# A change to a kernel

A Trainium2 kernel in Tile. Each change is traced through the code before it is run; then its result is given, and at the end why.

## The inputs

From the reference program:

~~~python
D_MODEL = 1024
BATCH = 1
SEQ = 256
DEPTH = 2
DN_HEADS = 8
DN_DK = 128
DN_DV = 128
DN_CONV = 4
DN_CHUNK = 64
SB_HEADS = 8
SB_DH = 64
SB_BLOCK = 128
D_FF = 3584
N_EXPERTS = 8
TOP_K = 2
MOE_BLOCK = 128
EPS = 1e-6
N_DENSE = (DEPTH + 1) // 2
N_MOE = DEPTH // 2
N_BRANCH = 2
DN_QK = DN_HEADS * DN_DK
DN_V = DN_HEADS * DN_DV
SB_W = SB_HEADS * SB_DH
_WIDTHS = (2 * DN_QK + DN_V, DN_V, DN_HEADS, DN_HEADS, SB_W, SB_W, SB_W, N_BRANCH * D_MODEL)
IN_COLS = sum(_WIDTHS)
SPLIT_AT = tuple(int(s) for s in np.cumsum(_WIDTHS)[:-1])
kernel_name = "hybrid_deltanet_stickbreaking_moe_adaln"
_drawn_inputs = setup_inputs
def setup_inputs(seed: int = 0) -> dict:
    key = jax.random.key(seed)
    ks = jax.random.split(key, 26)
    f32 = jnp.float32
    def nrm(k, shape, scale):
        return jax.random.normal(k, shape, f32) * scale
    L = DEPTH
    dt = jnp.exp(jax.random.uniform(ks[9], (L, DN_HEADS), f32, math.log(1e-3), math.log(1e-1)))
    return {
        "x": nrm(ks[0], (BATCH, SEQ, D_MODEL), 1.0),
        "c": nrm(ks[1], (BATCH, D_MODEL), 1.0),
        "ada_w": nrm(ks[2], (L, D_MODEL, 6 * D_MODEL), 0.5 * D_MODEL ** -0.5),
        "ada_b": nrm(ks[3], (L, 6 * D_MODEL), 0.02),
        "norm_mix": 1.0 + nrm(ks[4], (L, D_MODEL), 0.05),
        "norm_ffn": 1.0 + nrm(ks[5], (L, D_MODEL), 0.05),
        "w_in": nrm(ks[6], (L, D_MODEL, IN_COLS), D_MODEL ** -0.5),
        "conv_w": nrm(ks[7], (L, DN_CONV, 2 * DN_QK + DN_V), DN_CONV ** -0.5),
        "dn_a_log": jnp.log(jax.random.uniform(ks[8], (L, DN_HEADS), f32, 1.0, 16.0)),
        "dn_dt_bias": dt + jnp.log(-jnp.expm1(-dt)),
        "dn_out_norm": 1.0 + nrm(ks[10], (L, DN_DV), 0.05),
        "w_up_dn": nrm(ks[11], (L, DN_V, D_MODEL), DN_V ** -0.5),
        "w_up_sb": nrm(ks[12], (L, SB_W, D_MODEL), SB_W ** -0.5),
        "w_out": nrm(ks[13], (L, D_MODEL, D_MODEL), D_MODEL ** -0.5),
        "ffn_w1": nrm(ks[14], (N_DENSE, D_MODEL, D_FF), D_MODEL ** -0.5),
        "ffn_w3": nrm(ks[15], (N_DENSE, D_MODEL, D_FF), D_MODEL ** -0.5),
        "ffn_w2": nrm(ks[16], (N_DENSE, D_FF, D_MODEL), D_FF ** -0.5),
        "router_w": nrm(ks[17], (N_MOE, D_MODEL, N_EXPERTS), D_MODEL ** -0.5),
        "router_b": nrm(ks[18], (N_MOE, N_EXPERTS), 0.01),
        "moe_w1": nrm(ks[19], (N_MOE, N_EXPERTS, D_MODEL, D_FF), D_MODEL ** -0.5),
        "moe_w3": nrm(ks[20], (N_MOE, N_EXPERTS, D_MODEL, D_FF), D_MODEL ** -0.5),
        "moe_w2": nrm(ks[21], (N_MOE, N_EXPERTS, D_FF, D_MODEL), D_FF ** -0.5),
        "final_norm": 1.0 + nrm(ks[22], (D_MODEL,), 0.05),
    }
def setup_inputs(seed=0):
    import zlib
    import numpy as np
    out = dict(_drawn_inputs(seed))
    spreads = {}
    factors = {'norm_mix': 2.989, 'dn_out_norm': 5.083, 'router_b': 32.734, 'norm_ffn': 4.529}
    for name, (base, spread) in spreads.items():
        noise = np.random.default_rng([zlib.crc32(name.encode()), seed]).standard_normal(out[name].shape)
        drawn = base * np.exp(spread * noise) if base else spread * noise
        out[name] = __import__('jax').numpy.asarray(drawn.astype(out[name].dtype))
    for name, factor in factors.items():
        out[name] = (out[name] * factor).astype(out[name].dtype)
    return out
~~~

## The kernel

This version passes the check below. Parts that the changes do not touch are left out, as marked.

~~~python
from collections import deque
from contextlib import ExitStack, contextmanager
from itertools import chain
import numpy as np
import concourse.bass as bass
import concourse.tile as tile
from concourse import mybir
from concourse._compat import with_exitstack
F32 = mybir.dt.float32
F32R = mybir.dt.float32r
BF16 = mybir.dt.bfloat16
I32 = mybir.dt.int32
U32 = mybir.dt.uint32
AF = mybir.ActivationFunctionType
ALU = mybir.AluOpType
AX = mybir.AxisListType
P = 128
S = 256
D = 1024
KC = D // P
H = 8
HP = H // 2
CH = 64
NCH = S // CH
DEPTH = 2
DFF = 3584
NE = 8
SBH = 8
SBD = 64
EPS = 1e-6
NEG = -1e30
C_K, C_V, C_Z, C_BA, C_SQ, C_SK, C_SV, C_GD, C_GS = 1024, 2048, 3072, 4096, 4112, 4624, 5136, 5648, 6672
CST = {}
def constants():
    cols, at = [], 0
    def put(name, a):
        nonlocal at
        CST[name] = (at, at + a.shape[1])
        at += a.shape[1]
        cols.append(a.astype(np.float32))
    p = np.arange(P)[:, None]
    j = np.arange(P)[None, :]
    c = p % CH
    e = np.arange(CH)[None, :]
    put("ident", p == j)
    put("t64", c <= e)
    put("sl", e < c)
    for k in range(6):
        put(f"m{k}", ((c >> (k + 1)) == (e >> (k + 1))) & ((c >> k) & 1 == 1) & ((e >> k) & 1 == 0))
    put("i64", c == e)
    put("tril", p >= j)
    put("before", p < j)
    put("iota", np.broadcast_to(j, (P, P)))
    CST["kept"] = (0, at)
    tri = np.where(p < j, 0.0, NEG)
    put("mask", np.concatenate([tri, np.zeros((P, P)), tri], axis=1))
    return np.ascontiguousarray(np.concatenate(cols, axis=1))
_CST = constants()
@with_exitstack
def trunk_kernel(
    ctx: ExitStack,
    tc: tile.TileContext,
    x_in, c_in, ada_w, ada_b, norm_mix, norm_ffn, w_in, conv_w, dn_a_log, dn_dt_bias, dn_out_norm,
    w_up_dn, w_up_sb, w_out, ffn_w1, ffn_w3, ffn_w2, router_w, router_b, moe_w1, moe_w3, moe_w2,
    final_norm, cst_in, out, tap=lambda name, ap: None, stop=None,
):
    nc = tc.nc
    V, A, G, T = nc.vector, nc.scalar, nc.gpsimd, nc.tensor
    pc = ctx.enter_context(tc.tile_pool(name="pc", bufs=1))
    pw = ctx.enter_context(tc.tile_pool(name="pw", bufs=1))
    fixed = dict(raw=3, hi=3, lo=3, sm=28)
    phase_m = dict(r8=4, r4=2, f8=6, f4=6, t2=6, i2=5, s2=4)
    banks_m = dict(g=2, s=2, a=3, v=1)
    phase_f = dict(raw2=3, hi2=3, lo2=3, r8=2, f4=4, t2=4, t2r=4)
    phase_b = dict(raw2=4, hi2=2, lo2=2, r4=6, f8=1, f4=2, t2=5, t2r=4, gt=2, xn=2, pe=2, pte=2)
    pools = dict(raw=pw, hi=pw, lo=pw, sm=pc)
    bufs = dict(fixed)
    uid = [0]
    def mk(tag, shape, dt=F32):
        uid[0] += 1
        import sys
        fr=sys._getframe(1)
        while fr.f_code.co_name in ('bank','sm'): fr=fr.f_back
        return pools[tag].tile(shape, dt, tag=tag, name=f"{tag}_{fr.f_code.co_name}{fr.f_lineno}_{uid[0]}", bufs=bufs[tag])
    turn = {}
    def ring(kind):
        own = bufs[kind + "2"] if kind + "2" in pools else 0
        i = turn.get(kind, 0)
        turn[kind] = (i + 1) % (bufs[kind] + own)
        return kind if i < bufs[kind] else kind + "2"
    @contextmanager
    def phase(name, tags, banks):
        with (
            tc.tile_pool(name=name, bufs=1, reuse_waits="tile") as pool,
            tc.tile_pool(name=name + "p", bufs=1, space=bass.MemoryType.PSUM, reuse_waits="tile") as pp,
        ):
            for t, n in tags.items():
                pools[t], bufs[t] = pool, n
            for t, n in banks.items():
                pools[t], bufs[t] = pp, n
            turn.clear()
            yield
        for t in tags:
            del pools[t]
    def bank(tag):
        return mk(tag, [P, 512])
    def sm(shape, dt=F32):
        n = int(np.prod(shape[1:]))
        t = mk("sm", [P, 16], dt)
        r = t[:, :n]
        if len(shape) == 3:
            r = r.rearrange("p (a b) -> p a b", b=shape[2])
        return r
    csil = pc.tile([P, KC], F32, tag="csil", name="csil")
    nc.scalar.dma_start(csil, c_in[0].rearrange("(k p) -> p k", p=P))
    A.activation(csil, csil, AF.Silu)
    kept = CST["kept"][1]
    cst = pc.tile([P, kept], F32, tag="cst", name="cst")
    nc.scalar.dma_start(cst, cst_in[:, 0:kept])
    C = {k: cst[:, a:b] for k, (a, b) in CST.items() if b <= kept}
    ident = C["ident"]
    ones = pc.tile([P, P], F32, tag="ones", name="ones")
    G.memset(ones, 1.0)
    identb = pc.tile([P, P], BF16, tag="identb", name="identb")
    maskb = pc.tile([P, 3 * P], BF16, tag="maskb", name="maskb")
    A.copy(identb, ident)
    x = pc.tile([P, 2, D], F32, tag="x", name="x")
    nc.scalar.dma_start(x, x_in[0].rearrange("(b p) d -> p b d", p=P))
    cols = [pc.tile([P, 80], F32, tag=f"cols{l}", name=f"cols{l}") for l in range(DEPTH)]
    convc = [pc.tile([P, 4, 24], F32, tag=f"conv{l}", name=f"conv{l}") for l in range(DEPTH)]
    hrow = pc.tile([P, 2, 2 * H], F32, tag="hrow", name="hrow")
    def setup(l):
        if l == 0:
            mask = mk("t2", [P, 512])[:, : 3 * P]
            nc.scalar.dma_start(mask, cst_in[:, kept : kept + 3 * P])
            A.copy(maskb, mask)
        rows = mk("t2", [P, 512])[:, :P]
        G.memset(rows, 0.0)
        nc.scalar.dma_start(rows[0:48, :], ada_b[l].rearrange("(r p) -> r p", p=P))
        nc.scalar.dma_start(rows[48:56, :], norm_mix[l].rearrange("(r p) -> r p", p=P))
        nc.scalar.dma_start(rows[56:64, :], norm_ffn[l].rearrange("(r p) -> r p", p=P))
        nc.scalar.dma_start(rows[64:65, :], dn_out_norm[l : l + 1, :])
        rows2 = mk("t2", [P, 512])[:, :P]
        G.memset(rows2, 0.0)
        nc.scalar.dma_start(rows2[0:96, :], conv_w[l].rearrange("j (r p) -> (j r) p", p=P))
        ps = bank("a")
        T.transpose(ps[:, 0:P], rows, ident)
        T.transpose(ps[:, P : 2 * P], rows2, ident)
        A.copy(cols[l], ps[:, 0:80])
        A.copy(convc[l], ps[:, P : P + 96].rearrange("p (j r) -> p j r", r=24))
        nc.scalar.dma_start(hrow[:, l, 0:H], dn_dt_bias[l : l + 1, :].partition_broadcast(P))
        nc.scalar.dma_start(hrow[:, l, H : 2 * H], dn_a_log[l : l + 1, :].partition_broadcast(P))
    modc = [pc.tile([P, 48], F32, tag=f"mod{l}", name=f"mod{l}") for l in range(DEPTH)]
    def ada_unit(l, m, acc, q):
        raw = mk("raw", [P, 2048])
        rv = raw.rearrange("p (k n) -> p k n", n=D)
        nc.sync.dma_start(
            rv, ada_w[l, 256 * q : 256 * q + 256, m * D : (m + 1) * D].rearrange("(k p) n -> p k n", p=P)
        )
        for k in range(2):
            s = csil[:, 2 * q + k : 2 * q + k + 1]
            if q == 0 and k == 0:
                V.tensor_scalar(acc, rv[:, k, :], s, None, ALU.mult)
            else:
                V.scalar_tensor_tensor(acc, rv[:, k, :], s, acc, ALU.mult, ALU.add)
    def ada_end(l, m, acc):
        ps = bank("a")
        for j in range(KC):
            T.matmul(ps[:, j : j + 1], acc[:, j * P : (j + 1) * P], ones[:, 0:1], start=True, stop=True)
        V.tensor_add(modc[l][:, m * KC : (m + 1) * KC], ps[:, 0:KC], cols[l][:, m * KC : (m + 1) * KC])
    ada_todo = []
    def ada_queue(l, mods):
        for m in mods:
            acc = []
            for q in range(4):
                def unit(l=l, m=m, q=q, acc=acc):
                    if q == 0:
                        acc.append(mk("f4", [P, D]))
                    ada_unit(l, m, acc[0], q)
                    if q == 3:
                        ada_end(l, m, acc[0])
                ada_todo.append(unit)
    def ada_tick(n=1):
        for _ in range(n):
            if ada_todo:
                ada_todo.pop(0)()
    awc = [pc.tile([P, 2, KC], F32, tag=f"aw{l}", name=f"aw{l}") for l in range(DEPTH)]
    def rsqrt(v, shape):
        n = int(np.prod(shape[1:]))
        y, a, b = sm([P, n]), sm([P, n]), sm([P, n])
        V.tensor_scalar(y.bitcast(I32), v.bitcast(I32), -0.5, 1597463007.0, ALU.mult, ALU.add)
        for _ in range(3):
            V.tensor_mul(a, y, y)
            V.scalar_tensor_tensor(b, a, -0.5, v, ALU.mult, ALU.mult)
            V.scalar_tensor_tensor(y, b, 1.5, y, ALU.add, ALU.mult)
        return y
    def load(src, kc, n):
        raw = mk(ring("raw"), [P, 2048])
        rv = raw[:, : kc * n].rearrange("p (k n) -> p k n", n=n)
        nc.sync.dma_start(rv, src)
        return rv
    def split(part, kc, n):
        hi = mk(ring("hi"), [P, 1024], F32R)
        lo = mk(ring("lo"), [P, 1024], F32R)
        hv = hi[:, : kc * n].rearrange("p (k n) -> p k n", n=n)
        lv = lo[:, : kc * n].rearrange("p (k n) -> p k n", n=n)
        A.copy(hv, part)
        V.tensor_sub(lv, part, hv.bitcast(F32))
        return hv, lv
    pieces = deque()
    def fill(n):
        for _ in range(n):
            while pieces and next(pieces[0], pieces) is pieces:
                pieces.popleft()
    def drain(gens):
        for g in gens:
            for _ in g:
                pass
    def until(g):
        while g in pieces:
            fill(1)
    def gemm_t(src, kc, n, act, each):
        xh, xl = act
        rv = load(src.rearrange("(k p) n -> p k n", p=P), kc, n)
        for b0 in range(n // 256):
            ps = bank("g")
            pv = ps.rearrange("p (b t) -> p b t", t=S)
            for b in range(2):
                cb = 2 * b0 + b
                hv, lv = split(rv[:, :, cb * P : (cb + 1) * P], kc, P)
                for k in range(kc):
                    T.matmul(pv[:, b, :], hv[:, k, :], xh[:, k, :], start=(k == 0), stop=False)
                for k in range(kc):
                    T.matmul(pv[:, b, :], hv[:, k, :], xl[:, k, :], start=False, stop=False)
                for k in range(kc):
                    T.matmul(pv[:, b, :], lv[:, k, :], xh[:, k, :], start=False, stop=(k == kc - 1))
                if b == 0:
                    yield
            each(b0, pv)
            yield
    def gemm_n(src, act, each):
        xh, xl = act
        rv = load(src.rearrange("(k p) n -> p k n", p=P), KC, 256)
        parts = [split(rv[:, 4 * q : 4 * q + 4, :], 4, 256) for q in range(2)]
        ps = bank("g")
        pv = ps.rearrange("p (b t) -> p b t", t=256)
        for b in range(2):
            w = slice(b * P, (b + 1) * P)
            for q, (hv, lv) in enumerate(parts):
                for i in range(4):
                    k = 4 * q + i
                    T.matmul(pv[:, b, :], xh[:, k, w], hv[:, i, :], start=(k == 0), stop=False)
                    T.matmul(pv[:, b, :], xl[:, k, w], hv[:, i, :], start=False, stop=False)
                for i in range(4):
                    k = 4 * q + i
                    T.matmul(pv[:, b, :], xh[:, k, w], lv[:, i, :], start=False, stop=(k == KC - 1))
            if b == 0:
                yield
        each(pv)
        yield
    ssp = pc.tile([P, 2, 4], F32, tag="ssp", name="ssp")
    def sumsq(b, w, part):
        junk = mk("t2", [P, 512])[:, : w.stop - w.start]
        A.activation(junk, x[:, b, w], AF.Square, accum_out=ssp[:, b, part : part + 1])
    def inv_rms(parts):
        v, y, t, h = sm([P, 2]), sm([P, 2]), sm([P, 2]), sm([P, 2])
        V.tensor_reduce(v, ssp[:, :, 0:parts], AX.X, ALU.add)
        V.tensor_scalar(v, v, 1.0 / D, EPS, ALU.mult, ALU.add)
        V.tensor_scalar(y.bitcast(I32), v.bitcast(I32), -0.5, 1597463007.0, ALU.mult, ALU.add)
        V.tensor_scalar(h, v, -0.5, None, ALU.mult)
        cols = [slice(b, b + 1) for b in range(2)]
        for _ in range(3):
            for c in cols:
                V.scalar_tensor_tensor(t[:, c], y[:, c], h[:, c], y[:, c], ALU.mult, ALU.mult)
            for c in cols:
                V.scalar_tensor_tensor(y[:, c], t[:, c], 1.5, y[:, c], ALU.add, ALU.mult)
        return y
    def unit_rows(parts):
        r = inv_rms(parts)
        xn = []
        for b in range(2):
            t = mk("f4", [P, D])
            V.tensor_scalar(t, x[:, b, :], r[:, b : b + 1], None, ALU.mult)
            xn.append(t)
        return xn
    def scales(l, first):
        m_sc, w0 = (1, 48) if first else (4, 56)
        aw = awc[l][:, 0 if first else 1]
        V.scalar_tensor_tensor(
            aw, modc[l][:, m_sc * KC : (m_sc + 1) * KC], 1.0, cols[l][:, w0 : w0 + KC], ALU.add, ALU.mult
        )
        return aw
    def normed(l, first, xn):
        scales(l, first)
        m_sh = 0 if first else 3
        hh = mk("r8", [P, KC, S], F32R)
        hl = mk("r8", [P, KC, S], F32R)
        for g in range(KC // 2):
            ps = bank("a")
            pv = ps.rearrange("p (k t) -> p k t", t=S)
            for k in range(2):
                for b in range(2):
                    kc = 2 * g + k
                    T.transpose(pv[:, k, b * P : (b + 1) * P], xn[b][:, kc * P : (kc + 1) * P], ident)
            h32 = mk("t2", [P, 512]).rearrange("p (k t) -> p k t", t=S)
            affine(hh[:, 2 * g : 2 * g + 2, :], hl[:, 2 * g : 2 * g + 2, :], h32, pv, l, 0 if first else 1, m_sh, 2 * g)
        return hh, hl
    def affine(hi, lo, h32, pv, l, i, m_sh, kc0):
        for k in range(2):
            aw = awc[l][:, i, kc0 + k : kc0 + k + 1]
            sh = modc[l][:, m_sh * KC + kc0 + k : m_sh * KC + kc0 + k + 1]
            A.activation(hi[:, k, :], pv[:, k, :], AF.Identity, bias=sh, scale=aw)
            V.tensor_scalar(h32[:, k, :], pv[:, k, :], aw, sh, ALU.mult, ALU.add)
        V.tensor_sub(lo, h32, hi.bitcast(F32))
    def narrow_weights(src, n):
        raw = mk("t2", [P, 512])[:, : KC * n].rearrange("p (k n) -> p k n", n=n)
        nc.scalar.dma_start(raw, src.rearrange("(k p) n -> p k n", p=P))
        w = mk(ring("hi"), [P, 1024], F32R)
        G.memset(w.bitcast(F32), 0.0)
        wv = w.rearrange("p (k n) -> p k n", n=P)
        A.copy(wv[:, :, 0:n], raw)
        V.tensor_sub(wv[:, :, n : 2 * n], raw, wv[:, :, 0:n].bitcast(F32))
        return wv
    def narrow(wv, n, act):
        ps = bank("a")
        for i, part in enumerate(act):
            for k in range(KC):
                T.matmul(ps[:, 0:S], wv[:, k, :], part[:, k, :], start=(i == 0 and k == 0), stop=(i == 1 and k == KC - 1))
        t = mk("t2", [P, 512])
        A.copy(t[0 : 2 * n, 0:S], ps[0 : 2 * n, 0:S])
        ps = bank("a")
        for b in range(2):
            T.transpose(ps[:, 2 * n * b : 2 * n * (b + 1)], t[0 : 2 * n, b * P : (b + 1) * P], ident[0 : 2 * n, 0 : 2 * n])
        return ps[:, 0 : 4 * n].rearrange("p (b h n) -> p b n h", b=2, h=2)
    def gate_rows(l, m):
        gt = mk("gt" if "gt" in pools else "f4", [P, D])
        for j in range(2):
            ps = bank("a")
            dg = mk("t2", [P, 4, P])
            V.tensor_tensor(
                dg, ident.unsqueeze(1).broadcast_to([P, 4, P]),
                modc[l][:, m * KC + 4 * j : m * KC + 4 * j + 4].unsqueeze(2).broadcast_to([P, 4, P]), ALU.mult,
            )
            T.matmul(ps, ones, dg.rearrange("p k n -> p (k n)"), start=True, stop=True)
            A.copy(gt[:, j * 512 : (j + 1) * 512], ps)
        return gt
    def mixer(l, act, wba, router=None):
        wl = w_in[l]
        ba = pc.tile([P, 2, 16], F32, tag="ba", name=f"ba{l}")
        V.tensor_reduce(ba, narrow(wba, 16, act), AX.X, ALU.add)
        bg = pc.tile([P, 2, 16], F32, tag="bg", name=f"bg{l}")
        e0, e1, e2 = sm([P, 2, H]), sm([P, 2, H]), sm([P, 2, H])
        A.activation(e0, ba[:, :, 0:H], AF.Exp, scale=-1.0)
        V.tensor_scalar(e0, e0, 1.0, None, ALU.add)
        V.reciprocal(bg[:, :, 0:H], e0)
        nega = sm([P, H])
        A.activation(nega, hrow[:, l, H : 2 * H], AF.Exp)
        V.tensor_tensor(e1, ba[:, :, H : 2 * H], hrow[:, l, 0:H].unsqueeze(1).broadcast_to([P, 2, H]), ALU.add)
        A.activation(e2, e1, AF.Abs)
        A.activation(e2, e2, AF.Exp, scale=-1.0)
        A.activation(e2, e2, AF.Ln, bias=1.0)
        V.scalar_tensor_tensor(e1, e1, 0.0, e2, ALU.max, ALU.add)
        V.scalar_tensor_tensor(
            bg[:, :, H : 2 * H], e1, -1.0, nega.unsqueeze(1).broadcast_to([P, 2, H]), ALU.mult, ALU.mult
        )
        hs = pc.tile([P, 6, HP, NCH], F32, tag="hs", name=f"hs{l}")
# ... lines 367 to 408 left out
        elast = pc.tile([P, NCH, H], F32, tag="elast", name=f"elast{l}")
# ... lines 410 to 423 left out
        def conv(pv, base, out):
# ... lines 425 to 430 left out
            for b in range(2):
                i = base + b
                for j in (2, 1, 0):
                    s = 3 - j
                    V.scalar_tensor_tensor(
                        dst[:, b, s:], src[:, b, : S - s], cw[:, j, i : i + 1], dst[:, b, s:], ALU.mult, ALU.add
                    )
            A.activation(
# ... lines 439 to 444 left out
        def natural(ct):
            ps = bank("v")
            pn = ps.rearrange("p (n d) -> p n d", d=P)
            for n in range(NCH):
                T.transpose(pn[:, n, :], ct[:, n].rearrange("p h c -> p (h c)"), ident)
            return pn
        def inv_norm(ct):
            sqr = mk("t2", [P, NCH, P])
            A.activation(sqr, ct.rearrange("p n h c -> p n (h c)"), AF.Square)
            ps = bank("s")
            for n in range(NCH):
                T.matmul(ps[:, n : n + 1], sqr[:, n, :], ones[:, 0:1], start=True, stop=True)
            v = sm([P, NCH])
            V.tensor_scalar(v, ps[:, 0:NCH], EPS, None, ALU.add)
            return rsqrt(v, [P, NCH])
        def on_k(p, pv):
            ct = mk("t2", [P, NCH, 2, CH])
            conv(pv, 8 + 2 * p, ct)
            rk = inv_norm(ct)
            pn = natural(ct)
            V.tensor_tensor(kn[:, p], pn, rk.unsqueeze(2).broadcast_to([P, NCH, P]), ALU.mult)
            ps = bank("v")
            for n in range(NCH):
                T.transpose(ps[:, n * P : (n + 1) * P], kn[:, p, n, :], ident)
            A.copy(kT[:, p].rearrange("p n h c -> p (n h c)"), ps)
        def on_q(p, pv):
            ct = qT[:, p]
            conv(pv, 2 * p, ct)
            rq = inv_norm(ct)
            V.tensor_scalar(rqs[:, p], rq, float(P**-0.5), None, ALU.mult)
        def on_v(p, pv):
            ct = mk("t2", [P, NCH, 2, CH])
            conv(pv, 16 + 2 * p, ct)
            pn = natural(ct)
            V.tensor_tensor(vb[:, p], pn, beta[:, p].unsqueeze(2).broadcast_to([P, NCH, P]), ALU.mult)
# ... lines 480 to 482 left out
        def proj(base, u, each):
            yield from gemm_t(wl[:, base + 256 * u : base + 256 * u + 256], KC, 256, act, lambda _, pv: each(u, pv))
        def z_unit(u):
            yield from proj(C_Z, u, lambda u, pv: A.activation(zs[:, 2 * u : 2 * u + 2, :], pv, AF.Silu))
            ada_tick()
        def sq_unit(u):
            if u == 0:
                late["sqk"] = mk("f8", [P, 8, S])
            yield from proj(
                C_SQ, u,
                lambda u, pv: A.activation(late["sqk"][:, 2 * u : 2 * u + 2, :], pv, AF.Copy, scale=SBD**-0.5),
            )
        def sk_unit(u):
            yield from proj(C_SK, u, lambda u, pv: A.copy(late["sqk"][:, 4 + 2 * u : 6 + 2 * u, :], pv))
        def sv_unit(u):
            yield from gemm_n(wl[:, C_SV + 256 * u : C_SV + 256 * u + 256], act,
                              lambda pv: A.copy(sv[:, :, 256 * u : 256 * u + 256], pv))
# ... lines 500 to 506 left out
        def inner(f, src, dec, dst):
            pv = bank("a").rearrange("p (i e) -> p i e", e=CH)
            for i in range(8):
                q, n = 2 * f + i // NCH, i % NCH
                for hp in range(2):
                    o = slice(hp * CH, hp * CH + CH)
                    T.matmul(pv[o, i, :], kT[:, q, n, hp, :], src[:, q, n, hp, :], start=True, stop=True)
            V.tensor_tensor(dst[:, 8 * f : 8 * f + 8], pv, dec[:, 8 * f : 8 * f + 8], ALU.mult)
        def inner_q():
            for f in range(2):
                inner(f, qT, du, qk)
                for p in (2 * f, 2 * f + 1):
                    V.tensor_tensor(qT[:, p], qT[:, p], er[:, p], ALU.mult)
                    V.tensor_tensor(kn[:, p], kn[:, p], egl[:, p].unsqueeze(2).broadcast_to([P, NCH, P]), ALU.mult)
                yield
# ... lines 522 to 524 left out
        def blocks(lhsT, rhs):
            pv = bank("a").rearrange("p (i e) -> p i e", e=CH)
            for i in range(8):
                for hp in range(2):
                    o = slice(hp * CH, hp * CH + CH)
                    T.matmul(pv[o, i, :], lhsT[o, i, :], rhs[o, i, :], start=True, stop=True)
            return pv
        def inverse(f):
            hf = slice(8 * f, 8 * f + 8)
# ... lines 534 to 557 left out
        def stick():
            sq, sk = late["sqk"][:, 0:4], late["sqk"][:, 4:8]
            rows = [slice(hp * SBD, hp * SBD + SBD) for hp in range(2)]
            for q0 in (0, 2):
# ... lines 562 to 584 left out
                for at, t in heads:
                    V.scalar_tensor_tensor(t, at, 0.0, t, ALU.max, ALU.add)
                yield
                for i, (at, t) in enumerate(heads):
# ... lines 589 to 606 left out
        def gs_unit(u):
            if u == 0:
                late["ms"] = mk("f8", [P, KC, S])
            yield from proj(
                C_GS, u, lambda u, pv: A.copy(late["ms"][:, 2 * u : 2 * u + 2, :], pv)
            )
            ada_tick()
        def gd_unit(u):
            if u == 0:
                late["gd"] = mk("f8", [P, KC, S])
            yield from proj(
                C_GD, u, lambda u, pv: A.activation(late["gd"][:, 2 * u : 2 * u + 2, :], pv, AF.Tanh, scale=0.5)
            )
            ada_tick()
        def up_sb_unit(u):
            def each(b0, pv):
                ms = late["ms"][:, 4 * u + 2 * b0 : 4 * u + 2 * b0 + 2, :]
                V.scalar_tensor_tensor(ms, ms, 1.0, pv, ALU.add, ALU.mult)
            yield from gemm_t(w_up_sb[l][:, 512 * u : 512 * u + 512], 4, 512, (oh, ol), each)
            ada_tick()
        def side():
            st, gs = stick(), chain.from_iterable(gs_unit(u) for u in range(4))
            for _ in st:
                yield
                if next(gs, gs) is not gs:
                    yield
            yield from gs
            for u in range(4):
                ms = late["ms"][:, 2 * u : 2 * u + 2, :]
                A.activation(ms, ms, AF.Tanh, scale=0.5)
# ... lines 637 to 658 left out
        for n in range(NCH):
# ... lines 660 to 694 left out
            ss, v, s2 = sm([P, HP]), sm([P, HP]), sm([P, HP])
            V.tensor_reduce(ss, sqr, AX.X, ALU.add)
            V.tensor_mul(s2, rqs[:, :, n], rqs[:, :, n])
            V.scalar_tensor_tensor(v, ss, 1.0 / P, s2, ALU.mult, ALU.mult)
            V.tensor_scalar(v, v, EPS, None, ALU.add)
            rr = rsqrt(v, [P, HP])
            V.tensor_mul(rr, rr, rqs[:, :, n])
# ... lines 702 to 708 left out
            V.scalar_tensor_tensor(
                of, pT.rearrange("p (h c) -> p h c", c=CH), cols[l][:, 64:65], zs[:, :, tw], ALU.mult, ALU.mult
            )
            A.copy(th[:, :, tw], of)
# ... lines 713 to 721 left out
        for u in range(4):
            def on_dn(_, pv, u=u):
                w = slice(2 * u, 2 * u + 2)
                V.scalar_tensor_tensor(gd[:, w, :], gd[:, w, :], 1.0, pv, ALU.add, ALU.mult)
                V.tensor_add(ms[:, w, :], ms[:, w, :], gd[:, w, :])
                A.activation(mh[:, w, :], ms[:, w, :], AF.Copy, scale=0.5)
                V.scalar_tensor_tensor(
                    ml[:, w, :], ms[:, w, :], 0.5, mh[:, w, :].bitcast(F32), ALU.mult, ALU.subtract
                )
            drain([gemm_t(w_up_dn[l][:, 256 * u : 256 * u + 256], KC, 256, (th, tl), on_dn)])
            ada_tick()
        tap(f"mh{l}", mh.bitcast(F32))
        for u in range(4):
            def on_out(pv, u=u):
                w = slice(256 * u, 256 * u + 256)
                t = mk("t2", [P, 2, 256])
                for b in range(2):
                    V.tensor_mul(t[:, b], pv[:, b], gt[:, w])
                for b in range(2):
                    V.tensor_add(x[:, b, w], x[:, b, w], t[:, b])
                    sumsq(b, w, u)
                if router:
                    router.columns(u)
            if router and u == 0:
                router.begin()
            drain([gemm_n(w_out[l][:, 256 * u : 256 * u + 256], (mh, ml), on_out)])
            ada_tick()
        tap(f"xm{l}", x)
    def ffn(l, j, act):
        gt = gate_rows(l, 5)
        acc = [[bank("a") for _ in range(2)] for _ in range(2)]
        NF = DFF // 256
        for f in range(NF):
# ... lines 755 to 759 left out
            def on3(_, pv):
                V.tensor_mul(sl, sl, pv)
                A.copy(gh, sl)
                V.tensor_sub(gl, sl, gh.bitcast(F32))
            drain([gemm_t(ffn_w3[j][:, w], KC, 256, act, on3)])
            rv = load(ffn_w2[j][w, :].rearrange("(k p) n -> p k n", p=P), 2, D)
            for k in range(2):
                hv, lv = split(rv[:, k : k + 1, :], 1, D)
                for b in range(2):
                    tw = slice(b * P, (b + 1) * P)
                    for nb in range(2):
                        nw = slice(512 * nb, 512 * nb + 512)
                        first, last = f == 0 and k == 0, f == NF - 1 and k == 1
                        T.matmul(acc[b][nb], gh[:, k, tw], hv[:, 0, nw], start=first, stop=False)
                        T.matmul(acc[b][nb], gh[:, k, tw], lv[:, 0, nw], start=False, stop=False)
                        T.matmul(acc[b][nb], gl[:, k, tw], hv[:, 0, nw], start=False, stop=last)
            ada_tick(2)
        for b in range(2):
            for nb in range(2):
                nw = slice(512 * nb, 512 * nb + 512)
                t = mk("t2", [P, 512])
                V.tensor_mul(t, acc[b][nb], gt[:, nw])
                V.tensor_add(x[:, b, nw], x[:, b, nw], t)
                sumsq(b, nw, nb)
        tap(f"xf{l}", x)
    rb = pc.tile([P, NE], F32, tag="rb", name="rb")
    rw = pc.tile([P, 2, KC, NE], F32, tag="rw", name="rw")
    rt = pc.tile([P, 6, 2, NE], F32, tag="rt", name="rt")
    class Router:
        def __init__(self, l, j):
            nc.scalar.dma_start(rb, router_b[j : j + 1, :].partition_broadcast(P))
            nc.scalar.dma_start(rw[:, 0], router_w[j].rearrange("(k p) n -> p k n", p=P))
            self.l = l
        def begin(self):
# ... lines 794 to 796 left out
            for k in range(KC):
                sh = modc[self.l][:, 3 * KC + k : 3 * KC + k + 1]
                T.matmul(ps[0:NE, 0:1], rw[:, 0, k, :], sh, start=(k == 0), stop=(k == KC - 1))
            c, dg = sm([P, 1]), sm([P, NE])
# ... lines 801 to 804 left out
            V.tensor_add(rb, rb, ps[:, 0:NE])
            self.acc = bank("s")
        def columns(self, g):
            ps = bank("a")
            pv = ps.rearrange("p (k t) -> p k t", t=S)
            for k in range(2):
                kc = 2 * g + k
                for b in range(2):
                    T.transpose(pv[:, k, b * P : (b + 1) * P], x[:, b, kc * P : (kc + 1) * P], ident)
            xt = mk("t2", [P, 512])
            A.copy(xt, ps)
            for k in range(2):
                T.matmul(
                    self.acc[0:NE, 0:S], rw[:, 1, 2 * g + k, :], xt[:, k * S : (k + 1) * S],
                    start=(g == 0 and k == 0), stop=(g == KC // 2 - 1 and k == 1),
                )
        def end(self, r):
            t = mk("t2", [P, 512])
            A.copy(t[0:NE, 0:S], self.acc[0:NE, 0:S])
            ps = bank("a")
            for b in range(2):
                T.transpose(ps[:, b * NE : (b + 1) * NE], t[0:NE, b * P : (b + 1) * P], ident[0:NE, 0:NE])
            for b in range(2):
                V.scalar_tensor_tensor(
                    rt[:, 0, b], ps[:, b * NE : (b + 1) * NE], r[:, b : b + 1], rb, ALU.mult, ALU.add
                )
    def route():
# ... lines 832 to 843 left out
        ps = bank("a")
# ... lines 845 to 850 left out
        den = sm([P, 2])
        V.tensor_reduce(den, wgt, AX.X, ALU.add)
        V.reciprocal(den, den)
        V.tensor_tensor(wgt, wgt, den.unsqueeze(2).broadcast_to([P, 2, 2]), ALU.mult)
        V.tensor_tensor(wt, eq, wgt[:, :, 0:1].broadcast_to([P, 2, NE]), ALU.mult)
        V.tensor_tensor(tmp, tmp, wgt[:, :, 1:2].broadcast_to([P, 2, NE]), ALU.mult)
        V.tensor_add(wt, wt, tmp)
        return oa, wt, pos
    def fullest(oa):
        ps = bank("a")
        T.matmul(ps[:, 0:NE], ones, oa[:, 0, :], start=True, stop=False)
        T.matmul(ps[:, 0:NE], ones, oa[:, 1, :], start=False, stop=True)
        most = pc.tile([P, 1], F32, tag="most", name="most")
        mosti = pc.tile([P, 1], I32, tag="mosti", name="mosti")
        V.tensor_reduce(most, ps[:, 0:NE], AX.X, ALU.max)
        V.tensor_copy(mosti, most)
        return mosti
    def experts(l, j, xnh, xnl, oa, wt, pos, fm, beside, gated, fold):
        pes = {}
        def gather(e0):
# ... lines 871 to 874 left out
                    V.tensor_scalar(
                        pe[:, b, e, :], C["iota"], pos[:, b, e0 + e : e0 + e + 1], oa[:, b, e0 + e : e0 + e + 1],
                        ALU.is_equal, ALU.mult,
                    )
            parts = [[mk("r4", [P, KC, P], F32R) for _ in range(2)] for _ in range(2)]
            for e in range(2):
                gath[e0 + e] = parts[e]
            for g in range(KC // 2):
                ps = bank("a")
                pv = ps.rearrange("p (k t) -> p k t", t=2 * P)
                for k in range(2):
                    kc = 2 * g + k
                    n = 0
                    for b in range(2):
                        for src in (xnh, xnl):
                            T.matmul(
                                pv[:, k, :], src[:, b, kc * P : (kc + 1) * P],
                                pe[:, b].rearrange("p e s -> p (e s)"),
                                start=(n == 0), stop=(n == 3),
                            )
                            n += 1
                h32 = mk("t2", [P, 512]).rearrange("p (k t) -> p k t", t=2 * P)
                k2 = slice(2 * g, 2 * g + 2)
                for k in range(2):
                    aw = awc[l][:, 1, 2 * g + k : 2 * g + k + 1]
                    sh = modc[l][:, 3 * KC + 2 * g + k : 3 * KC + 2 * g + k + 1]
                    A.activation(h32[:, k, :], pv[:, k, :], AF.Identity, bias=sh, scale=aw)
                for e in range(2):
                    gh, gl = parts[e]
                    t = h32[:, :, e * P : (e + 1) * P]
                    A.copy(gh[:, k2, :], t)
                    V.tensor_sub(gl[:, k2, :], t, gh[:, k2, :].bitcast(F32))
        def halves(src, kc, n):
            rv = load(src.rearrange("(k p) n -> p k n", p=P), kc, n)
            for i in range(2):
                yield split(rv[:, i * kc // 2 : (i + 1) * kc // 2, :], kc // 2, n)
        def up(wsrc, xh, xl):
            ps = bank("g")
            for u in range(2):
                for i, (hv, lv) in enumerate(halves(wsrc[512 * u : 512 * u + 512, :], 4, 512)):
                    k0 = 4 * u + 2 * i
                    for k in range(2):
                        T.matmul(ps, xh[:, k0 + k, :], hv[:, k, :], start=(k0 + k == 0), stop=False)
                        T.matmul(ps, xl[:, k0 + k, :], hv[:, k, :], start=False, stop=False)
                    for k in range(2):
                        T.matmul(ps, xh[:, k0 + k, :], lv[:, k, :], start=False, stop=(k0 + k == KC - 1))
            return ps
        NF = DFF // 512
        st = {}
        def begin(e):
            ps = bank("a")
            for b in range(2):
                T.matmul(
                    ps[:, S : S + 1], pes[e // 2][:, b, e % 2, :].bitcast(F32), wt[:, b, e : e + 1],
                    start=(b == 0), stop=(b == 1),
                )
            for b in range(2):
                T.transpose(ps[:, b * P : (b + 1) * P], pes[e // 2][:, b, e % 2, :].bitcast(F32), ident)
            pte = mk("pte", [P, S], F32R)
            A.copy(pte, ps[:, 0:S])
            ws = sm([P, 1])
            V.tensor_copy(ws, ps[:, S : S + 1])
            st[e] = (pte, ws, [bank("a"), bank("a")])
        def hidden(e, f):
            w = slice(512 * f, 512 * f + 512)
            xh, xl = gath[e]
            p1 = up(moe_w1[j, e][:, w], xh, xl)
            s1 = mk("t2", [P, 512])
            A.activation(s1, p1, AF.Silu)
            yield
            p3 = up(moe_w3[j, e][:, w], xh, xl)
            V.tensor_mul(s1, s1, p3)
            yield s1
        def turned(s1):
            pg = bank("a")
            for k in range(4):
                T.transpose(pg[:, k * P : (k + 1) * P], s1[:, k * P : (k + 1) * P], ident)
            gh = mk("t2r", [P, 512], F32R)
            gl = mk("t2r", [P, 512], F32R)
            A.copy(gh, pg)
            V.tensor_sub(gl, pg, gh.bitcast(F32))
            return gh, gl
        def down(e, f, gh, gl):
            ye = st[e][2]
            for u in range(2):
                r0 = 512 * f + 256 * u
                for i, (hv, lv) in enumerate(halves(moe_w2[j, e][r0 : r0 + 256, :], 2, D)):
                    kk = 2 * u + i
                    gs = slice(kk * P, (kk + 1) * P)
                    first, last = f == 0 and kk == 0, f == NF - 1 and kk == 3
                    for nb in range(2):
                        nw = slice(512 * nb, 512 * nb + 512)
                        T.matmul(ye[nb], gh[:, gs], hv[:, 0, nw], start=first, stop=False)
                        T.matmul(ye[nb], gl[:, gs], hv[:, 0, nw], start=False, stop=False)
                    for nb in range(2):
                        nw = slice(512 * nb, 512 * nb + 512)
                        T.matmul(ye[nb], gh[:, gs], lv[:, 0, nw], start=False, stop=last)
        def finish(e):
            pte, ws, ye = st.pop(e)
            yh = mk("f4", [P, D], F32R)
            yl = mk("f4", [P, D], F32R)
            for nb in range(2):
                nw = slice(512 * nb, 512 * nb + 512)
                A.activation(yh[:, nw], ye[nb], AF.Copy, scale=ws)
                V.scalar_tensor_tensor(yl[:, nw], ye[nb], ws, yh[:, nw].bitcast(F32), ALU.mult, ALU.subtract)
            for b in range(2):
                for nb in range(2):
                    nw = slice(512 * nb, 512 * nb + 512)
                    ps = bank("a")
                    T.matmul(ps, pte[:, b * P : (b + 1) * P], yh[:, nw], start=True, stop=False)
                    T.matmul(ps, pte[:, b * P : (b + 1) * P], yl[:, nw], start=False, stop=True)
                    if e == 0:
                        A.copy(fm[:, b, nw], ps)
                    elif beside and e == NE - 1:
                        gated(b, nb, ps, True)
                    else:
                        V.tensor_add(fm[:, b, nw], fm[:, b, nw], ps)
            if beside and e == NE - 2:
                fold(False)
        gath = {}
        gather(0)
        late = None
        for e in range(NE):
            begin(e)
            for f in range(NF):
                h = hidden(e, f)
                next(h)
                if late:
                    g = turned(late[2])
                s1 = next(h)
                if late:
                    down(late[0], late[1], *g)
                    if late[1] == NF - 1:
                        finish(late[0])
                late = (e, f, s1)
                if beside and e == 0 and f == 1:
                    beside()
                if e % 2 == 1 and f == 3 and e < NE - 1:
                    gather(e + 1)
        g = turned(late[2])
        down(late[0], late[1], *g)
        finish(late[0])
    def moe(l, j, r):
        oa, wt, pos = route()
        xnh = mk("xn", [P, 2, D], F32R)
        xnl = mk("xn", [P, 2, D], F32R)
        r1 = sm([P, 2])
        V.tensor_copy(r1[:, 0:1], r[:, 0:1])
        V.scalar_tensor_tensor(r1[:, 1:2], oa[:, 1, 0:1], 0.0, r[:, 1:2], ALU.mult, ALU.add)
        for b in range(2):
            A.activation(xnh[:, b, :], x[:, b, :], AF.Copy, scale=r[:, b : b + 1])
            V.scalar_tensor_tensor(
                xnl[:, b, :], x[:, b, :], r1[:, b : b + 1], xnh[:, b, :].bitcast(F32), ALU.mult, ALU.subtract
            )
        fm = mk("f8", [P, 2, D])
        late = {}
        def beside():
            late["gt"] = gate_rows(l, 5)
            late["fn"] = mk("gt", [P, D])
            nc.scalar.dma_start(late["fn"], final_norm.unsqueeze(0).partition_broadcast(P))
            late["most"] = fullest(oa)
        def gated(b, h, src, last):
            w = slice(512 * h, 512 * h + 512)
            t = mk("t2", [P, 512])
            V.tensor_mul(t, src, late["gt"][:, w])
            V.tensor_add(x[:, b, w], x[:, b, w], t)
            if last:
                sumsq(b, w, h)
        def fold(last):
            for b in range(2):
                for h in range(2):
                    gated(b, h, fm[:, b, 512 * h : 512 * h + 512], last)
        experts(l, j, xnh, xnl, oa, wt, pos, fm, beside, gated, fold)
        many = nc.values_load(late["most"][0:1, 0:1], min_val=0, max_val=S)
        with tc.If(many > P):
            V.tensor_scalar(pos, pos, float(-P), None, ALU.add)
            experts(l, j, xnh, xnl, oa, wt, pos, fm, None, gated, fold)
            fold(True)
        return late["fn"]
    with phase("m0", phase_m, banks_m):
        setup(0)
        ada_queue(0, [1, 0])
        ada_tick(4)
        for b in range(2):
            for h in range(2):
                sumsq(b, slice(512 * h, 512 * h + 512), h)
        ada_tick(2)
        xn = unit_rows(2)
        ada_tick(2)
        wba = narrow_weights(w_in[0][:, C_BA : C_BA + 16], 16)
        act = normed(0, True, xn)
        tap("h0", act[0].bitcast(F32))
        setup(1)
        ada_queue(0, [2, 3, 4, 5])
        mixer(0, act, wba)
        ada_tick(99)
    with phase("f0", phase_f, dict(g=3, a=5)):
        ada_queue(1, range(6))
        ffn(0, 0, normed(0, False, unit_rows(4)))
        ada_tick(99)
    if stop == "l0":
        nc.sync.dma_start(out[0].rearrange("(b p) d -> p b d", p=P), x)
        return
    with phase("m1", phase_m, banks_m):
        wba = narrow_weights(w_in[1][:, C_BA : C_BA + 16], 16)
        router = Router(1, 0)
        mixer(1, normed(1, True, unit_rows(2)), wba, router)
        rms = inv_rms(4)
        router.end(rms)
    with phase("e1", phase_b, dict(g=2, a=6)):
        fn = moe(1, 0, rms)
        r = inv_rms(2)
        for b in range(2):
            V.scalar_tensor_tensor(x[:, b, :], x[:, b, :], r[:, b : b + 1], fn, ALU.mult, ALU.mult)
            nc.sync.dma_start(out[0].rearrange("(b p) d -> p b d", p=P)[:, b, :], x[:, b, :])
_INS = [
    "x", "c", "ada_w", "ada_b", "norm_mix", "norm_ffn", "w_in", "conv_w", "dn_a_log", "dn_dt_bias", "dn_out_norm",
    "w_up_dn", "w_up_sb", "w_out", "ffn_w1", "ffn_w3", "ffn_w2", "router_w", "router_b", "moe_w1", "moe_w3",
    "moe_w2", "final_norm",
]
_OUTS = [((1, S, D), "float32")]
def kernel(**inputs):
    import concourse.bacc as _bacc
    from concourse.bass_utils import run_bass_kernel_spmd as _run
    nc = _bacc.Bacc("TRN2", target_bir_lowering=False, num_devices=1)
    arrays, args = {}, []
    for name in _INS:
        a = np.ascontiguousarray(inputs[name])
        arrays[f"in_{name}_dram"] = a
        args.append(nc.dram_tensor(f"in_{name}_dram", a.shape, mybir.dt.from_np(a.dtype), kind="ExternalInput").ap())
    arrays["in_cst_dram"] = _CST
    args.append(nc.dram_tensor("in_cst_dram", _CST.shape, F32, kind="ExternalInput").ap())
    for i, (shape, dtype) in enumerate(_OUTS):
        dt = mybir.dt.from_np(np.dtype(dtype))
        args.append(nc.dram_tensor(f"out_{i}_dram", shape, dt, kind="ExternalOutput").ap())
    with tile.TileContext(nc) as tc:
        trunk_kernel(tc, *args)
    r = _run(nc, [arrays], core_ids=[0])
    return r.results[0]["out_0_dram"]
~~~

## The check

Each version is built for the chip and then run in the instruction-level simulator with its race detector on. The run must end, and the outputs must be finite and agree with the reference within bounds. A version can fail by a data race, a semaphore race, a deadlock, NaN or inf, wrong values, a read of memory that it has not written, or a refusal by the build. The simulator fills memory that was never written with NaN and refuses most reads of bytes that still belong to an earlier tile. Tile gives a tile its slot at its first write; tiles of one tag take their slots in the order in which the code first writes them, while other ready work may be reordered; a deadlock over slots is found when the kernel is built.

## Change 1, to the kernel above

~~~diff
--- before.py
+++ after.py
@@ -151,12 +151,15 @@
         nc.scalar.dma_start(hrow[:, l, 0:H], dn_dt_bias[l : l + 1, :].partition_broadcast(P))
         nc.scalar.dma_start(hrow[:, l, H : 2 * H], dn_a_log[l : l + 1, :].partition_broadcast(P))
     modc = [pc.tile([P, 48], F32, tag=f"mod{l}", name=f"mod{l}") for l in range(DEPTH)]
-    def ada_unit(l, m, acc, q):
+    def ada_load(l, m, q):
         raw = mk("raw", [P, 2048])
         rv = raw.rearrange("p (k n) -> p k n", n=D)
         nc.sync.dma_start(
             rv, ada_w[l, 256 * q : 256 * q + 256, m * D : (m + 1) * D].rearrange("(k p) n -> p k n", p=P)
         )
+        return rv
+    def ada_unit(l, m, acc, q):
+        rv = ada_load(l, m, q)
         for k in range(2):
             s = csil[:, 2 * q + k : 2 * q + k + 1]
             if q == 0 and k == 0:
@@ -167,6 +170,17 @@
         ps = bank("a")
         for j in range(KC):
             T.matmul(ps[:, j : j + 1], acc[:, j * P : (j + 1) * P], ones[:, 0:1], start=True, stop=True)
+        V.tensor_add(modc[l][:, m * KC : (m + 1) * KC], ps[:, 0:KC], cols[l][:, m * KC : (m + 1) * KC])
+    def ada_direct(l, m):
+        ps = bank("a")
+        for q in range(4):
+            rv = ada_load(l, m, q)
+            for k in range(2):
+                for j in range(KC):
+                    T.matmul(
+                        ps[:, j : j + 1], rv[:, k, j * P : (j + 1) * P], csil[:, 2 * q + k : 2 * q + k + 1],
+                        start=(q == 0 and k == 0 and j == 0), stop=(q == 3 and k == 1),
+                    )
         V.tensor_add(modc[l][:, m * KC : (m + 1) * KC], ps[:, 0:KC], cols[l][:, m * KC : (m + 1) * KC])
     ada_todo = []
     def ada_queue(l, mods):
@@ -1052,15 +1066,14 @@
             fold(True)
         return late["fn"]
     with phase("m0", phase_m, banks_m):
-        setup(0)
-        ada_queue(0, [1, 0])
+        ada_queue(0, [1])
         ada_tick(4)
         for b in range(2):
             for h in range(2):
                 sumsq(b, slice(512 * h, 512 * h + 512), h)
-        ada_tick(2)
         xn = unit_rows(2)
-        ada_tick(2)
+        setup(0)
+        ada_direct(0, 0)
         wba = narrow_weights(w_in[0][:, C_BA : C_BA + 16], 16)
         act = normed(0, True, xn)
         tap("h0", act[0].bitcast(F32))
~~~

### Trace

1. The diff, hunk by hunk.
- `ada_load` is split out of `ada_unit`: tag `raw`, 3 slots of [128, 2048] fp32, one DMA on the sync queue.
- `ada_unit` now calls `ada_load`; its arithmetic stays the same.
- New `ada_direct(l, m)`: one bank of tag `a`, four `raw` tiles, 64 matmuls into columns 0 to 7, one `tensor_add` into `modc[l]`.
- In phase `m0`: `ada_queue(0, [1, 0])` becomes `[1]`, and two `ada_tick(2)` calls disappear.
- In phase `m0`: `setup(0)` moves from the first line to after `unit_rows(2)`, and `ada_direct(0, 0)` follows it.

2. `ada_load` and `ada_unit`. `rv` is the view of `raw` as [128, 2, 1024], returned to the caller. The DMA writes all 2048 columns: rows 256q to 256q+255 as (k p), k = 0, 1. `ada_unit` reads `rv[:, 0, :]` and `rv[:, 1, :]`. Same bytes, same order of issue. The split changes nothing.

3. `ada_direct`: operands. Stationary `rv[:, k, j*128:(j+1)*128]` is [128, 128] fp32 in SBUF, moving `csil[:, 2q+k]` is [128, 1] fp32 in SBUF, and the output is `ps[:, j:j+1]`, [128, 1] fp32 in PSUM. These have the same kinds and shapes as in `ada_end`, and TensorE reads SBUF and writes PSUM, so they are legal. The contraction runs over the partitions, which hold input index 256q + 128k + p. `csil` was loaded as `"(k p) -> p k"`, so column 2q+k holds exactly that index. The product is right.

4. `ada_direct`: accumulation flags. Does one start for eight columns lose partial sums? Trip q=0, k=0, j=0 has `start=True`: the Trainium skill's PSUM page says that this clears the bits of the whole bank over the quadrants written, here all four. Trip j=1 has start false and its column bit is clear, so it overwrites; likewise j=2 to 7. Middle trip q=1, k=1, j=5: the bit of column 5 is set, so it adds. Last trip q=3, k=1, j=7: it adds, with stop set. No second start touches the bank, and no other tile owns it while `ps` lives. The eight sums are therefore correct.

5. `ada_direct`: slots. Four loads rotate over 3 `raw` slots. The fourth needs the slot of q=0 (or whichever of the earlier ones is oldest), released after that tile's 16 matmuls, which depend only on that DMA and on `csil`. Those matmuls wait for nothing later. `ps` is one of 3 banks of tag `a`; `ada_end` and `setup(0)` used one each before, both released by their own readers. There is no cycle in these lines.

6. `ada_direct`: its last line reads `cols[0][:, 0:8]`. The call follows `setup(0)`, whose `A.copy(cols[l], ps[:, 0:80])` writes columns 0 to 79. That read is covered.

7. The reordered block, traced from the phase's first line. `ada_queue(0, [1])` appends units for m=1, q = 0, 1, 2, 3: four closures. `ada_tick(4)` pops and runs four.
- q=0: `acc.append(mk("f4", [P, D]))`, then `V.tensor_scalar(acc, ...)` for k=0 and an accumulate for k=1.
- q=1 and q=2: accumulates only.
- q=3: accumulates, then `if q == 3: ada_end(l, m, acc[0])` runs inside the same tick.

8. `ada_end(0, 1, acc)` ends with `V.tensor_add(modc[l][:, m * KC : (m + 1) * KC], ps[:, 0:KC], cols[l][:, m * KC : (m + 1) * KC])`. With m=1 this reads `cols[0][:, 8:16]`. Question: who has written those bytes by then? `cols` is created by `cols = [pc.tile([P, 80], F32, tag=f"cols{l}", ...)]`, which only names the tile. The only printed write is `A.copy(cols[l], ps[:, 0:80])` in `setup`. No memset of `cols` is printed, and the omitted parts lie inside later functions, none called before this point.

9. Could the moved `setup(0)` still be ordered ahead of that read? Tile derives dependencies from the order in which the code issues accesses. The read in `ada_end` is traced first and the copy in `setup(0)` comes later, so the pair becomes a write after a read: the copy waits for the add, not the reverse. Before the change `setup(0)` was the first line of the phase, which made the copy precede the add. That edge went with the move. Reordering of ready work cannot restore it.

10. Is the read possibly harmless? `cols0` has its own tag in `pc`, with one buffer, and no earlier tile carries it. Its slot comes with the first write, which at this read has not happened. So the add takes a tile with no written bytes; were an address present, the fill there would be NaN. The result would go to `modc[0][:, 8:16]`, which `scales(0, True)` uses for `awc` (m_sc = 1), so the bad value would not be ignored. Nothing recomputes m=1 later: the next queue is `[2, 3, 4, 5]`.

11. Remaining places. `sumsq` for four pieces takes four `t2` tiles of 6 and needs only `x`, loaded earlier. `unit_rows(2)` reads `ssp[:, :, 0:2]`, all four entries written by the `sumsq` calls. It takes two `f4` tiles beside `acc`, three of 6. `setup(0)` then takes `t2` tiles for the mask, `rows` and `rows2`; the earlier junk tiles are released by their own activations. `maskb` is written in `setup(0)`, before `mixer`. `hrow` and `convc[0]` are likewise read only in the mixer. `normed` reads `modc[0][:, 0:8]` from `ada_direct`, which is written in time. Only the m=1 read is out of place.

12. Weighing. The direct accumulation holds up by the bank-clearing rule. The fault is certain on every schedule: `ada_end(0, 1, ...)` reads `cols[0]` columns 8 to 15 before `setup(0)` writes them. It is met in the first few instructions of the kernel, ahead of any wrong or NaN output derived from it. The forecast is a failure by a read of memory never written; NaN further on would be its consequence, and a refusal at build over the unplaced tile is the less likely face of the same fault.

Verdict before the run: it reads memory that it has not written, or goes out of bounds (chance of passing: 2 in 100).

### Result

The version read memory that it had not written, or went out of bounds.

~~~text
RuntimeError: Attempt to read data for sbuf tensor cols0_73 (id: 12) accessed memory that's uninitialized
~~~

## Trying a fix

Step 8 found it. The message's `cols0_73` is the tile `cols0`, with 73 as name suffix and 12 as tensor id. The fourth unit's `ada_end` reads its columns 8 to 15. That unit alone has to follow `setup(0)`; the other three may stay ahead.

~~~diff
--- before.py
+++ after.py
@@ -1068,5 +1068,5 @@
     with phase("m0", phase_m, banks_m):
         ada_queue(0, [1])
-        ada_tick(4)
+        ada_tick(3)
         for b in range(2):
             for h in range(2):
@@ -1074,4 +1074,5 @@
         xn = unit_rows(2)
         setup(0)
+        ada_tick(1)
         ada_direct(0, 0)
         wba = narrow_weights(w_in[0][:, C_BA : C_BA + 16], 16)
~~~

The fourth unit now runs after the copy into `cols0` and before `normed` reads the m=1 scale. The accumulator lives across `unit_rows(2)`, which makes three `f4` tiles of 6; the three banks of `a` are released by their readers. The remaining risk is `ada_direct`, never run before: one start for eight columns. It is correct only while the j=0 matmul stays first in the queue, which code order makes likely. Chance of passing: 88 in 100.

The patched version stopped with an error in the simulator.

~~~text
RuntimeError: I-236: start=False matmul into a_ada_direct175_21_170 outside an open accumulation group in that PSUM bank (none started, already stopped, or the data belongs to another group): missing start=True?
~~~

### A second try, on top of the first

The first try's cause held: the read of `cols0` is gone, and a fault that it hid now shows. The message names the bank tile of `ada_direct`; 21 and 170 are likely numbering. Its eight columns share one start, at q=0, k=0, j=0, yet each column carries its own stop. The message leaves open which reason applies. Either column 1 at q=0 belongs to no started group, or the stop of column 0 at q=3, k=1 ends the only group before column 1's last matmul. A start per column would not do: each clears the bank's bits and later partial sums overwrite. A repair needs groups that open and close one after another. Holding all four loads needs 4 `raw` tiles of 3, so each q gets its own eight columns, with k innermost, and the vector engine adds the four partial sums.

~~~diff
--- before.py
+++ after.py
@@ -176,11 +176,14 @@
         for q in range(4):
             rv = ada_load(l, m, q)
-            for k in range(2):
-                for j in range(KC):
+            for j in range(KC):
+                at = q * KC + j
+                for k in range(2):
                     T.matmul(
-                        ps[:, j : j + 1], rv[:, k, j * P : (j + 1) * P], csil[:, 2 * q + k : 2 * q + k + 1],
-                        start=(q == 0 and k == 0 and j == 0), stop=(q == 3 and k == 1),
+                        ps[:, at : at + 1], rv[:, k, j * P : (j + 1) * P], csil[:, 2 * q + k : 2 * q + k + 1],
+                        start=(k == 0), stop=(k == 1),
                     )
-        V.tensor_add(modc[l][:, m * KC : (m + 1) * KC], ps[:, 0:KC], cols[l][:, m * KC : (m + 1) * KC])
+        total = sm([P, KC])
+        V.tensor_reduce(total, ps[:, 0 : 4 * KC].rearrange("p (q j) -> p j q", j=KC), AX.X, ALU.add)
+        V.tensor_add(modc[l][:, m * KC : (m + 1) * KC], total, cols[l][:, m * KC : (m + 1) * KC])
     ada_todo = []
     def ada_queue(l, mods):
~~~

There are 32 groups of two matmuls, each closed before the next start, as `gemm_t` does for its two halves. A start clears bits but leaves finished sums, and all 32 columns are written before the reduce. The columns fit the 512 of a bank, and the `sm` tile of 8 columns fits 16. The reduce reads PSUM through a strided view, as the one over `narrow` does. What remains is an unseen later fault. Chance of passing: 91 in 100.

The patched version passed the check.

The run confirms the patch, though not on a chip. Running the fourth unit after `setup(0)` cures the early read. The regrouping satisfies the simulator's group tracking; it gives up the sum held in PSUM across all four loads, adding a `tensor_reduce` and an `sm` tile. "A repair needs groups that open and close one after another" is too strong: the run shows that such groups are enough, not that nothing else would be. Going back to the sums of `ada_unit` would be another repair.

## Why change 1 failed

Tile orders only accesses that it has traced, so a write protects a read only when the code issues it first. The first run agrees with it. Before the change, `setup(0)` stood as the phase's first line, ahead of every tick.

A chip would be harmed by the early read: the add would take leftover SBUF bytes as the bias, and `scales` would feed them into `awc`.

The second fault is of another kind. Here the simulator takes a matmul with `start=False` only inside an open group in that PSUM bank, and a start over column 0 with a stop in each of eight columns does not give all of them that. The Trainium skill's PSUM page states what the chip does: a start clears the bits of the bank, a later write without one overwrites where the bit is clear and adds where it is set. By that rule the eight sums would come out right in queue order, so this fault is the check's rule on groups and not shown to be a wrong value.

The trace in hindsight. The forecast named the first failure rightly. Steps 7 to 9 decided it, tracing q = 3 into `ada_end` and finding no earlier writer of `cols[0]`. The result settles that the read was met in the run, not refused by the build.

Step 4 judged the flags by the chip's clearing rule alone. "The eight sums are therefore correct" may hold on a chip, but the simulator refused the accumulation once the first fault was gone. Step 12 repeats that the direct accumulation holds up, and step 11's "Only the m=1 read is out of place" speaks of order and leaves the flags uncovered. The patched version passes with 32 closed groups of two matmuls instead of eight long sums, which leaves the values of the single-start form untested.

Step 11's view of `maskb`, `convc` and `hrow` leans partly on left-out lines.

To carry over. When an initialisation call is moved later past queued closures, run by hand every unit that now comes before the call, each to its last line, and check every tile that it reads for a writer issued earlier in the code. Then judge new accumulation flags twice: by the chip's bits, and by whether each `start=False` matmul falls inside an open group in its PSUM bank, one started and not already stopped, without adding onto data that belongs to another group.
